# A change to a kernel

A Trainium2 kernel in raw Bass. Each change is traced through the code before it is run; then its result is given, and at the end why.

## The inputs

From the reference program:

~~~python
D_MODEL = 2048
BATCH = 1
SEQ = 256
DEPTH = 1
POOL_WIDTH = D_MODEL // 2
POOL_WINDOWS = (2, 4, 8, 16)
N_POOL_GROUPS = len(POOL_WINDOWS)
POOL_GROUP = POOL_WIDTH // N_POOL_GROUPS
N_Q_HEADS = 16
N_KV_HEADS = 4
GROUP = N_Q_HEADS // N_KV_HEADS
HEAD_DIM = D_MODEL // N_Q_HEADS
NSA_WIDTH = N_Q_HEADS * HEAD_DIM
KV_WIDTH = N_KV_HEADS * HEAD_DIM
CMP_BLOCK = 32
CMP_STRIDE = 16
CMP_HIDDEN = 2 * HEAD_DIM
SEL_BLOCK = 64
N_SEL = 16
WINDOW = 512
Q_BLOCK = 128
ROPE_THETA = 10000.0
EPS = 1e-6
NEG = -1e30
FORCE = 1e6
N_BRANCHES = 2
IN_SPLITS = (POOL_WIDTH, POOL_WIDTH, NSA_WIDTH, KV_WIDTH, KV_WIDTH, KV_WIDTH, KV_WIDTH,
             KV_WIDTH, KV_WIDTH, NSA_WIDTH, 3 * N_Q_HEADS)
D_IN = sum(IN_SPLITS)
HEAD_DIM_2 = 128
N_HEADS_A = D_MODEL // 256
N_KV_A = max(1, N_HEADS_A // 4)
N_HEADS_B = D_MODEL // 256
GRID_W = 64
NA_ROWS = 8
NA_COLS = 16
ROPE_AXIS_DIM = HEAD_DIM_2 // 2
D_FF = -(-(8 * D_MODEL) // (3 * 256)) * 256
NORM_EPS = 1e-6
def setup_inputs(seed=0):
    out = dict(first_inputs(seed))
    for name, value in second_inputs(seed + 1).items():
        if name != "x":
            out[name + "_2"] = value
    return out
def setup_inputs(seed=0):
    import zlib
    import numpy as np
    out = dict(_drawn_inputs(seed))
    spreads = {}
    factors = {'cmp_pe_k': 8.0,
     'cmp_w1_k': 3.286,
     'cmp_w2_k': 3.148,
     'cmp_pe_v': 7.384,
     'b_merge': 8.0,
     'b_ada_2': 3.214,
     'norm1_w_2': 8.0,
     'q_norm_w_2': 8.0,
     'k_norm_w_2': 8.0,
     'nat_rpb_2': 8.0,
     'norm2_w_2': 3.652}
    for name, (base, spread) in spreads.items():
        noise = np.random.default_rng([zlib.crc32(name.encode()), seed]).standard_normal(out[name].shape)
        drawn = base * np.exp(spread * noise) if base else spread * noise
        out[name] = __import__('jax').numpy.asarray(drawn.astype(out[name].dtype))
    for name, factor in factors.items():
        out[name] = (out[name] * factor).astype(out[name].dtype)
    return out
~~~

## The kernel

This version passes the check below. Parts that the changes do not touch are left out, as marked.

~~~python
from contextlib import ExitStack, contextmanager
import numpy as np
import concourse.bass as bass
from concourse import mybir
ALU = mybir.AluOpType
ACT = mybir.ActivationFunctionType
AX = mybir.AxisListType
F32 = mybir.dt.float32
F32R = mybir.dt.float32r
P = 128
S = 256
TB = S // P
D = 2048
KT = D // P
NC = 512
# ... lines 16 to 27 left out
NQ, NKV = 16, 4
# ... lines 29 to 32 left out
GRID_W, NA_ROWS, NA_COLS = 64, 8, 16
# ... lines 34 to 40 left out
T_K = D // 256
T_H = T_K // 2
T_Q = T_K // 4
PHASES = [
    ("kcvc", 2 * T_K), ("ks", T_K), ("kw", T_K), ("vs", T_K), ("cmp_k", 8), ("vw", T_K), ("cmp_v", 8), ("gbr", 1),
    ("q01", 2 * T_K), ("qup", 6 * T_K), ("nsa", 4 * 3 * T_K),
    ("merge1", 4 * (T_H + T_K)), ("out1", 4 * T_K),
    ("proj2", C_IN2 * T_K), ("gates2", 8 * T_K), ("merge2", 4 * 2 * T_H), ("out2", 4 * T_K),
    ("ff_first", 2 * T_K), ("ff", (FC - 1) * (2 * T_K + 4 * T_Q)), ("ff_last", 4 * T_Q),
]
T0, N_TILES = {}, 0
for _name, _n in PHASES:
    T0[_name] = N_TILES
    N_TILES += _n
CHUNKS = [
    ("kcvc", 2), ("ks", 1), ("kw", 1), ("vs", 1), ("cmp_k", 1), ("vw", 1), ("cmp_v", 1), ("gbr", 1),
    ("q01", 2), ("qup", 6), ("nsa", 12), ("merge1", 8),
    ("out1", 4), ("proj2", C_IN2), ("gates2", 8), ("merge2", 8), ("out2", 4),
    ("ff_first", 2), ("ff", 6 * (FC - 1)), ("ff_last", 4),
# ... lines 60 to 64 left out
ADA_TURN = {"proj": (12, 7), "nsa": (6, 4), "merge1": (18, 2), "proj2": (12, 4)}
# ... lines 66 to 88 left out
        self.sem, self.n, self.local = sem, 0, 0
# ... lines 90 to 101 left out
def build(nc, t):
    ctx = ExitStack()
    with ctx:
        K = 1024
# ... lines 106 to 113 left out
        def sem(name):
            return ctx.enter_context(nc.semaphore(name))
# ... lines 116 to 167 left out
        R = ADA + 20 * K
# ... lines 169 to 176 left out
        x1 = at("x1", R + 40 * K, [P, 4, TB, NC])
        fin1_b = at("fin1_b", R + 32 * K, [P, 4, NC])
        scale1_b = at("scale1_b", R + 16 * K, [P, 4, NC])
        shift1_b = at("shift1_b", R + 24 * K, [P, 4, NC])
        scale2_b = at("scale2_b", R + 8 * K, [P, 4, NC])
        shift2_b = at("shift2_b", R + 16 * K, [P, 4, NC])
        xw = at("xw", R + 56 * K, [P, 4, TB, NC])
        ya_hi = at("ya_hi", R, [P, 2, 4, S], F32R)
        yb_hi = at("yb_hi", R + 12 * K, [P, 2, 4, S], F32R)
        ya_lo = at("ya_lo", R + 56 * K, [P, 2, 4, S], F32R)
        yb_lo = at("yb_lo", R + 64 * K, [P, 2, 4, S], F32R)
        f_hi = at("f_hi", R, [P, 4, S], F32R)
        f_lo = at("f_lo", R + 4 * K, [P, 4, S], F32R)
        acc = at("acc", R + 8 * K, [P, 4, TB, NC])
        f2_hi = at("f2_hi", R + 56 * K, [P, 4, S], F32R)
        f2_lo = at("f2_lo", R + 60 * K, [P, 4, S], F32R)
        f_silu = at("f_silu", R + 24 * K, [P, TB, NC])
        f_act = at("f_act", R + 28 * K, [P, TB, NC])
        final_b = at("final_b", R + 32 * K, [P, 4, NC])
        xn = at("xn", SC, [P, 4, TB, NC])
        squares = at("squares", SC + 16 * K, [P, 2, NC])
        x0 = at("x0", R, [P, 4, TB, NC])
        ckT = at("ckT", SC, [P, 2, NKV, S])
        kbf = at("kbf", SC + 8 * K, [P, CMP_BLOCK, CMP_ROWS])
        kb_hi = at("kb_hi", SC + 16 * K, [P, CMP_BLOCK, CMP_ROWS], F32R)
        kb_lo = at("kb_lo", R, [P, CMP_BLOCK, CMP_ROWS], F32R)
        w2 = at("w2", SC + 8 * K, [P, 2, 2, HD])
        gbT = at("gbT", SC, [3 * NQ, S])
        kcr = at("kcr", SC + 10 * K, [N_CMP, NKV, HD])
        kct = at("kct", SC + 12 * K, [N_CMP, 4, NKV, HALF])
        hdn = at("hdn", SC + 24 * K, [CMP_ROWS, CMP_H])
        hdnT = at("hdnT", SC + 25 * K, [P, 2, 2, CMP_ROWS])
        prob = at("prob", SC, [P, 2, 4, S])
        rt = at("rt", SC, [P, 4, 4, HALF])
        kr1 = at("kr1", SC + 4 * K, [P, TB, 2, HD])
        pt = at("pt", SC + 8 * K, [P, 2, NC])
        qT = at("qT", SC + 12 * K, [P, 4, S])
        gT = at("gT", SC + 16 * K, [P, 4, S])
        qr = at("qr", SC + 20 * K, [P, TB, 4, HD])
        pcT = at("pcT", SC + 20 * K, [N_CMP, 2 * P])
        ot = at("ot", SC + 21 * K, [P, 2 * P])
        vg = at("vg", SC + 24 * K, [P, TB, 2, HD])
        vcg = at("vcg", SC + 26 * K, [N_CMP, HD])
        kT1 = at("kT1", R, [P, 2, S])
        gst1 = at("gst1", R + 2 * K, [P, TB, NC])
        vc = at("vc", R + 6 * K, [N_CMP, NKV, HD])
        band = at("band", R + 8 * K, [P, 4, TB, S])
        mix = at("mix", R + 16 * K, [P, 4, 2, POOL_G])
        poT = at("poT", SC, [P, 8, S])
        ya = at("ya", SC, [P, 4, TB, NC])
        ga = at("ga", SC + 16 * K, [P, TB, NC])
        gb = at("gb", SC + 20 * K, [P, TB, NC])
        ps = ctx.enter_context(nc.psum_tensor("ps", [P, 8, NC], F32))
        def pair(g):
            k = g.slot(2)
            return ps[:, 2 * k:2 * k + 2, :]
        raw_landed = [sem(f"raw_landed{k}") for k in range(RING)]
        hi_done, lo_done, tile_used = sem("hi_done"), sem("lo_done"), sem("tile_used")
        acc_free = sem("acc_free")
        half_done, half_free = sem("half_done"), sem("half_free")
        t_done, t_free = sem("t_done"), sem("t_free")
        ada_landed = [sem(f"ada_landed{k}") for k in range(ADA_RING)]
        ada_used, mod_kept = sem("ada_used"), sem("mod_kept")
        first_in = sem("first_in")
        x_in = [sem(f"x_in{c}") for c in range(4)]
        consts_in, c_in, c_ready = sem("consts_in"), sem("c_in"), sem("c_ready")
        norm_sq, norm_var, norm_std, rstd_ready = sem("norm_sq"), sem("norm_var"), sem("norm_std"), sem("rstd_ready")
        t_hi = sem("t_hi")
        proj_in = sem("proj_in")
        dve_chain, act_chain = sem("dve_chain"), sem("act_chain")
        ck_ready, kb_sum, kb_hi_done, kb_ready = sem("ck_ready"), sem("kb_sum"), sem("kb_hi_done"), sem("kb_ready")
        hdn_ready, hdnT_done, hdnT_ready, w2_in = sem("hdn_ready"), sem("hdnT_done"), sem("hdnT_ready"), sem("w2_in")
        cmp_done, kc_roped, kcT_done, cmp_ready = sem("cmp_done"), sem("kc_roped"), sem("kcT_done"), sem("cmp_ready")
        gbr_turned = sem("gbr_turned")
        band_in, po_done, po_copied, z_done = sem("band_in"), sem("po_done"), sem("po_copied"), sem("z_done")
        y_pool_ready = sem("y_pool_ready")
        scale_in, x1_in, fin_in = sem("scale_in"), sem("x1_in"), sem("fin_in")
        gate_sum, gates_out, gates_back = sem("gate_sum"), sem("gates_out"), sem("gates_back")
# ... lines 255 to 261 stand in the diff
        out_ready, out_done = sem("out_ready"), sem("out_done")
        hss_ready, hstd = sem("hss_ready"), sem("hstd")
        bias_in, bias_used = sem("bias_in"), sem("bias_used")
        class Attention:
            def __init__(self, kind, groups, branches, t_groups):
                self.kind, self.groups, self.br, self.tg = kind, groups, branches, t_groups
                self.q_ready = sem(kind + "_q_ready")
                self.v_ready = sem(kind + "_v_ready")
                self.aux_done = sem(kind + "_aux_done")
                self.aux_free = sem(kind + "_aux_free")
                self.qk_done = sem(kind + "_qk_done")
                self.max_ready = sem(kind + "_max_ready")
                self.exp_done = sem(kind + "_exp_done")
                self.p_ready = sem(kind + "_p_ready")
                self.pv_done = sem(kind + "_pv_done")
                self.o_ready = sem(kind + "_o_ready")
                self.y_hi_done = sem(kind + "_y_hi_done")
                self.y_done = sem(kind + "_y_done")
                self.nh = 4 // branches
                self.units = [(tb, h0) for tb in range(TB) for h0 in range(0, 4, self.nh)]
            def keys(self, tb):
                return P * (tb + 1) if self.kind == "nsa" else S
            def rounds(self, tb):
                if self.kind != "nsa":
                    return [[(0, sb)] for sb in range(TB)]
                return [[(b, 0) for b in range(2)]] if tb == 0 else [[(b, sb) for sb in range(TB)] for b in range(2)]
        nsa = Attention("nsa", NKV, 2, 2 + 2 + 2 * 2 + 2 * 3)
        gqa = Attention("gqa", 2, 1, 2 + 4)
        na = Attention("na", 2, 1, 2 + 2 + 4)
        nsa.fill = (8, 1, 3, 4, 3, 2, 3)
        gqa.fill = (6, 2, 3, 3, 2)
        na.fill = (2, 2, 4, 4, 4)
        nsa.chunks, gqa.chunks, na.chunks = 3, 2, 2
        HALF0 = {"nsa": 0, "gqa": 3 * nsa.groups, "na": 3 * nsa.groups + 2 * gqa.groups}
        TG, n = {}, 0
        for name, k in (("norm1", 8), ("nsa", nsa.tg * nsa.groups), ("pool", 4), ("merged1", 8),
                        ("norm2", 8), ("gqa", gqa.tg * 2), ("na", na.tg * 2), ("merged2", 8),
                        ("norm3", 8), ("ff", 2 * FC)):
            TG[name] = n
            n += k
        TH, n = {}, 0
        for name, k in (("norm1", 8), ("pool", 4), ("merged1", 8), ("norm2", 8), ("merged2", 8), ("norm3", 8),
                        ("ff", 2 * FC)):
            TH[name] = n
            n += k
        ROUNDS = [(0, 0), (1, 0), (0, 1), (1, 1), (2, 0), (2, 1), (3, 0), (3, 1)]
        SUM0, SQ0 = {"norm2": 0, "norm3": 5, "tail": 10}, {"norm2": 0, "norm3": 16, "tail": 24}
        BLOCK0, VAR0, XN0 = {"norm2": 0, "norm3": 1, "tail": 2}, {"norm2": 0, "norm3": 2, "tail": 4}, {"norm2": 0, "norm3": 8}
        MERGED = [(c, tb) for c in range(4) for tb in range(TB)]
        CMP_COL = NC - 2 * HD // 8
        CH_NSA = 80
        def score(k, w):
            return ps[:, 2 + k // 2, (k % 2) * S:(k % 2) * S + w]
        class Fill:
            def __init__(self, k, step, chunk):
                self.k, self.step, self.chunk, self.at = k, step, chunk, 0
            def __call__(self, n):
                for _ in range(n):
                    if self.at % T_K == T_K - 1:
                        self.chunk(self.at // T_K)
                    self.step(self.k + self.at)
                    self.at += 1
        block = ctx.enter_context(nc.Block())
        @block.sync
        def _(sp):
            ws = t["ws"]
            x_chunks = t["x"].rearrange("(b p) (c n) -> c p b n", b=TB, c=4)
            for k in range(RING):
                sp.dma_start(x0[:, k], x_chunks[k]).then_inc(x_in[k], 16)
                sp.dma_start(raw[:, k, :], ws[k]).then_inc(raw_landed[k], 16)
            laps = N_TILES // RING
            with sp.Fori(1, laps) as i:
                for k in range(RING):
                    sp.wait_ge(lo_done, RING * i + (k + 1 - RING))
                    sp.dma_start(raw[:, k, :], ws[RING * i + k]).then_inc(raw_landed[k], 16)
            for tile in range(laps * RING, N_TILES):
                sp.wait_ge(lo_done, tile + 1 - RING)
                sp.dma_start(raw[:, tile % RING, :], ws[tile]).then_inc(raw_landed[tile % RING], 16)
            for tb in range(TB):
                for c in range(4):
                    sp.wait_ge(out_ready, 4 * tb + c + 1)
                    sp.dma_start(t["out"][tb * P:(tb + 1) * P, c * NC:(c + 1) * NC], xn[:, c, tb, :])\
                        .then_inc(out_done, 16)
            sp.wait_ge(out_done, 16 * 4 * TB)
        @block.gpsimd
        def _(pool):
            for dst, name in ((ident, "ident"), (n1T, "n1T")):
                pool.dma_start(dst[:], t[name]).then_inc(first_in, 16)
            for c in range(4):
                pool.wait_ge(x_in[c], 16)
            small = [(trig1, "trig1"), (trigc, "trigc"), (causal, "causal"),
                     (cmask, "cmask"), (cvalid, "cvalid"), (n1T_2, "n1T_2"), (n2T_2, "n2T_2"),
                     (peT, "peT"), (b_adaT, "b_adaT")]
            for dst, name in small:
                pool.dma_start(dst[:], t[name]).then_inc(consts_in, 16)
            assert len(small) == N_CONSTS
            pool.dma_start(cb[:], t["c"].partition_broadcast(P)).then_inc(c_in, 16)
            pool.dma_start(bias_c[:], t["b_merge"][0].partition_broadcast(P)).then_inc(bias_c_in, 16)
            wa = t["wa"]
            def load_ada(k):
                pool.wait_ge(ada_used, (k + (1 - ADA_RING)).n)
                pool.dma_start(ada[:, k.slot(ADA_RING), :], wa[k.n]).then_inc(ada_landed[k.slot(ADA_RING)], 16)
            for k in range(ADA_RING):
                pool.dma_start(ada[:, k, :], wa[k]).then_inc(ada_landed[k], 16)
            early = 3 * ADA_TURN["proj"][0] // ADA_RING + 1
            with pool.Fori(1, early) as i:
                for k in range(ADA_RING):
                    load_ada(At(k, ADA_RING, i))
            pool.wait_ge(kb_ready, 2)
            pool.dma_start(w2[:], t["w2"]).then_inc(w2_in, 16)
            with pool.Fori(early, ADA0["nsa"] // ADA_RING + 1) as i:
                for k in range(ADA_RING):
                    load_ada(At(k, ADA_RING, i))
            def rows_store(n, a, b):
                pool.wait_ge(rows_ready, n)
                pool.dma_start(t["rows"][a:b].rearrange("a (k p) -> (a k) p", p=P), rowsT[0:(b - a) * KT, :])\
                    .then_inc(rows_out, 16)
            def row(n):
                return t["rows"][n].rearrange("(c n) -> c n", c=4).partition_broadcast(P)
            n = ADA_TURN["nsa"][0]
            def nsa_loads(i, at_i):
                for k in range(n):
                    load_ada(at_i(ADA0["nsa"] + ADA_RING + k))
                for c in range(2):
                    pool.wait_ge(gate_sum, 2 * i + c + 1)
                    pool.dma_start(bias_c[:], t["b_merge"][2 * i + c + 1].partition_broadcast(P)).then_inc(bias_c_in, 16)
            with pool.Fori(0, nsa.groups - 1) as i:
                nsa_loads(i, lambda k: At(k, n, i))
            pool.wait_ge(nsa.q_ready, nsa.groups)
            pool.dma_start(band[:], t["band"]).then_inc(band_in, 16)
            pool.wait_ge(nsa.v_ready, nsa.groups)
            pool.dma_start(mix[:], t["mix"]).then_inc(band_in, 16)
            nsa_loads(nsa.groups - 1, lambda k: At(k + n * (nsa.groups - 1)))
            pool.wait_ge(nsa.y_done, len(nsa.units) * nsa.groups + 1)
            pool.dma_start(scale_b[:], t["pool_scale"].partition_broadcast(P)).then_inc(scale_in, 16)
            def gates_load(b, c, used):
                pool.wait_ge(gate_used, used)
                for w, dst in enumerate((ga, gb)):
                    pool.dma_start(dst[:], t["gates"][b, 2 * c + w]).then_inc(gates_back, 16)
            pool.wait_ge(gates_out, 16 * 9)
            n = ADA_TURN["merge1"][0] // 2
            for c in range(4):
                gates_load(0, c, c + 1)
                if c == 0:
                    pool.wait_ge(bias_c_in, 16 * 9)
                    pool.dma_start(trig2[:], t["trig2"]).then_inc(trig2_in, 16)
                    pool.dma_start(qkn[:], t["qkn"].partition_broadcast(P)).then_inc(trig2_in, 16)
                for k in range(n):
# ... lines 410 to 424 stand in the diff
            pool.wait_ge(mod_ready, 2)
            for g in range(2):
                for tb in range(TB):
                    u = TB * g + tb
                    if u:
                        pool.wait_ge(bias_used, u)
                    for half in range(2):
                        tr = 2 * tb + half
                        for h in range(4):
                            pool.dma_start(
                                na_bias[64 * half:64 * half + 64, h, :],
                                t["rpb"][4 * g + h, :, (ROWS - 1 - tr) * GRID_W:(2 * ROWS - 1 - tr) * GRID_W])\
                                .then_inc(bias_in, 16)
                    if u == 1:
                        pool.wait_ge(gates_out, 16 * 11)
                        pool.wait_ge(gqa.y_done, len(gqa.units) * gqa.groups + 1)
                        gates_load(1, 0, 5)
            pool.wait_ge(gates_out, 16 * 17)
            for c in range(1, 4):
                gates_load(1, c, 4 + c + 1)
            rows_store(2, 2, 6)
            pool.wait_ge(rows_out, 32)
            pool.wait_ge(na.y_done, TB * na.groups + 1)
# ... lines 448 to 455 stand in the diff
            chain = Count(act_chain)
            def link(ins):
                chain.on(ins)
                act.wait_ge(act_chain, chain.n)
            def split(k):
                act.wait_ge(raw_landed[k.slot(RING)], k.lap(RING, 16))
                if not (k.i is None and k.base < RING):
                    act.wait_ge(tile_used, (k + (1 - RING)).n)
                act.activation(w_hi[:, k.slot(RING), :], raw[:, k.slot(RING), :], ACT.Copy).then_inc(hi_done, 1)
            def steps(k, n, last=N_TILES):
                for j in range(n):
                    if (k + j).i is not None or (k + j).base + RING < last:
                        split(k + (j + RING))
            def t_copy(r, dst, src=None):
                act.wait_ge(t_done, (r + 1).n)
                act.activation(dst, ps[:, 4 + r.slot(2), :] if src is None else src, ACT.Copy).then_inc(t_free, 1)
            squared = [0]
            def square(c, tb, weighted=False):
                n = squared[0]
                if n >= 2:
                    act.wait_ge(sq_done, n - 1)
                squared[0] += 1
                act.activation(squares[:, n % 2], (xw if weighted else x1)[:, c, tb, :], ACT.Square,
                               accum_out=sums[:, tb, int(weighted), c:c + 1]).then_inc(sq_done, 1)
            def chunk_squares(name, c):
                act.wait_ge(x_sum, SUM0[name] + c + 1)
                for tb in range(TB):
                    square(c, tb)
                if name == "norm2":
                    act.wait_ge(xw_ready, c + 1)
                    for tb in range(TB):
                        square(c, tb, True)
            def last_squares(name, tb):
                act.wait_ge(x_sum, SUM0[name] + 3 + tb + 1)
                square(3, tb)
                if name == "norm2":
                    act.wait_ge(xw_ready, 3 + tb + 1)
                    square(3, tb, True)
            def std(name, tb):
                act.wait_ge(var_ready, VAR0[name] + tb + 1)
                v = inv_rms[:, tb, 0:2 if name == "norm2" else 1]
                act.activation(v, v, ACT.Sqrt).then_inc(std_ready, 1)
            def across(name, kp):
                def round_hi(q):
                    c, tb = ROUNDS[q]
                    r = TG[name] + q
                    act.wait_ge(t_done, r + 1)
                    act.activation(a_hi[:, 4 * c:4 * c + 4, tb * P:(tb + 1) * P],
                                   ps[:, 4 + r % 2, :].rearrange("p (k s) -> p k s", k=4), ACT.Copy).then_inc(t_hi, 1)
                last_squares(name, 0)
                split(At(kp))
                std(name, 0)
                split(At(kp + 1))
                round_hi(0)
                split(At(kp + 2))
                split(At(kp + 3))
                round_hi(1)
                last_squares(name, 1)
                std(name, 1)
                round_hi(2)
                round_hi(3)
                split(At(kp + 4))
                split(At(kp + 5))
                round_hi(4)
                split(At(kp + 6))
                round_hi(5)
                split(At(kp + 7))
                round_hi(6)
                round_hi(7)
                for k in range(kp + 8, kp + 12):
                    split(At(k))
            def attention(a, i, g, tg, k, gc):
                nu = len(a.units)
# ... lines 529 to 533 left out
                def from_halves(dst, c, f):
                    s = [rstd[:, tb:tb + 1] if nsa_ else 1.0 for tb in range(TB)]
                    act.wait_ge(half_done, (hc + c + 1).n)
                    act.activation(dst[:, 0], ps[:, 0, :], f, scale=s[0]).then_inc(half_free, 1)
                    act.wait_ge(tile_used, (k + (c + 1) * T_K).n)
                    act.activation(dst[:, 1], ps[:, 1, :], f, scale=s[1]).then_inc(acc_free, 1)
# ... lines 540 to 589 left out
                for j in range(nu + 1):
                    if j < nu:
                        w = a.keys(a.units[j][0])
                        act.wait_ge(a.max_ready, (u0 + j + 1).n)
                        for row in range(4):
                            e = act.activation(prob[:, j % 2, row, 0:w], score(row, w), ACT.Exp,
                                               bias=nms[:, row:row + 1], scale=1.0 if na_ else SCALE,
                                               accum_out=den[:, row:row + 1])
# ... lines 598 to 611 left out
                    if j:
# ... lines 613 to 621 left out
                        else:
                            act.wait_ge(a.pv_done, (u0 + j + 1).n)
                            dst = yb_hi if na_ else ya_hi
                            act.activation(dst[:, i, :, tb * P:(tb + 1) * P],
# ... lines 626 to 660 left out
            def hidden(n):
                name = ("cmp_k", "cmp_v")[n]
                steps(At(T0[name]), 8)
                act.wait_ge(tile_used, T0[name] + 8)
# ... lines 665 to 683 left out
            act.wait_ge(tile_used, T0["cmp_k"] + 8)
# ... lines 685 to 689 left out
            act.wait_ge(tile_used, T0["gbr"] + 1)
# ... lines 691 to 713 left out
            def rows_copy(n, rows):
                act.wait_ge(rows_turned, n)
                if n > 1:
                    act.wait_ge(rows_out, 16 * (n - 1))
# ... lines 718 to 727 left out
            k = T0["merge1"]
# ... lines 729 to 741 left out
            steps(At(k + T_K), T_H)
            for c in range(1, 4):
                k = T0["merge1"] + c * (T_K + T_H)
# ... lines 745 to 748 left out
                steps(At(k + 6), T_K + T_H - 6)
# ... lines 750 to 763 left out
            out_chunks("out1", "norm2", "proj2", "merged1")
# ... lines 765 to 772 left out
            for c in range(4):
                k = T0["merge2"] + c * 2 * T_H
                if c == 0:
                    steps(At(k), 2 * T_H)
# ... lines 777 to 782 left out
            out_chunks("out2", "norm3", "ff_first", "merged2")
            def act_hi(j, dst):
                for r in range(2):
                    tr = At(TG["ff"] + r + 2 * j.base, 2 * j.per, j.i)
                    act.wait_ge(t_done, (tr + 1).n)
                    act.activation(dst[:, 2 * r:2 * r + 2, :], ps[:, 4 + tr.slot(2), :], ACT.Copy).then_inc(t_hi, 1)
# ... lines 789 to 799 left out
            gate_silu(At(G0["ff_first"]), At(0))
            steps(At(T0["ff_first"] + T_K), T_K)
# ... lines 802 to 821 left out
        def _(dve):
# ... lines 823 to 850 left out
            def rope(src, dst, tmp, trig, bcast):
# ... lines 852 to 855 left out
                chain.on(dve.tensor_tensor(dst[0], tmp[0], tmp[1], ALU.subtract))
                chain.on(dve.tensor_tensor(dst[1], tmp[2], tmp[3], ALU.add))
# ... lines 858 to 860 left out
            def attention(a, i, g, k, gc, ada0=None, kept=None):
# ... lines 862 to 866 left out
                def merge_gate(c):
                    if nsa_ and c:
# ... lines 869 to 874 left out
                        dve.wait_ge(tile_used, (k + (c + 1) * T_K).n)
# ... lines 876 to 883 left out
                else:
# ... lines 885 to 892 left out
                    def rope_k(src, dst):
                        rope((src[:, :, 0:HALF], src[:, :, HALF:HD]), (dst[:, :, 0:HALF], dst[:, :, HALF:HD]),
# ... lines 895 to 902 left out
                    else:
                        q = proj[:, i].rearrange("p t (h d) -> p t h d", h=4)
                        k_ = proj[:, 2, :, i * HD:(i + 1) * HD]
                        for w, (x, dst, n) in enumerate(((q, qr[:], 4), (k_.unsqueeze(2), kr2[:].unsqueeze(2), 1))):
                            s = hss[:, :, 4 * w:4 * w + n]
                            link(dve.tensor_tensor(dst, x, x, ALU.mult))
                            link(dve.tensor_reduce(s, dst, AX.X, ALU.add))
# ... lines 910 to 912 left out
                            link(dve.tensor_tensor(dst, x, s.unsqueeze(3).to_broadcast([P, TB, n, HD]), ALU.mult))
                            link(dve.tensor_tensor(dst, dst, qkn[:, w].unsqueeze(1).unsqueeze(1)
# ... lines 915 to 922 left out
                for j in range(nu + 1):
# ... lines 924 to 979 left out
                    if j:
# ... lines 981 to 983 left out
                        dst = {"nsa": (y_hi, y_lo), "gqa": (ya_hi, ya_lo), "na": (yb_hi, yb_lo)}[a.kind]
                        hi, lo = (d[:, i, h0:h0 + a.nh, tb * P:(tb + 1) * P] for d in dst)
# ... lines 986 to 1029 left out
            def block_sum(n, half):
                src = ckT[:, n].rearrange("p h (m l) -> p h m l", l=CMP_STRIDE)[:, :, half:half + N_CMP, :]
                ls = slice(half * CMP_STRIDE, (half + 1) * CMP_STRIDE)
                dst = kbf[:, ls, :].rearrange("p l (h m) -> p h m l", h=NKV)
                for h in range(NKV):
                    chain.on(dve.tensor_tensor(dst[:, h], src[:, h],
# ... lines 1036 to 1082 left out
            def both(row):
                return row.unsqueeze(1).to_broadcast([P, TB, NC])
# ... lines 1085 to 1099 left out
            def gate_part(blk, c, k, n, g, gate):
                dve.wait_ge(gates_back, 32 * c + 32 * (4 * blk + 1))
                dve.wait_ge(tile_used, k + n)
# ... lines 1103 to 1108 left out
            n = ADA_TURN["merge1"][0] // 2
            for c in range(4):
                k, g = T0["merge1"] + c * (T_K + T_H), G0["merge1"] + 2 * c
                a0, m0 = At(ADA0["merge1"] + n * c), n * (c % 2)
# ... lines 1113 to 1139 left out
                steps(At(k + T_K), T_H, a0 + 6, 3, m0 + 6)
                gate_part(0, c, k, T_K + T_H, g + 1, ga)
                merged_sum(c, g)
                if c % 2:
                    keep_modulation(At(ADA0["merge1"] + n * (c - 1)), 2 * n, At(KEPT0["merge1"] + c // 2))
            dve.wait_ge(x1_in, 32)
# ... lines 1146 to 1163 left out
            def across(name, kc, g, kp, add, spread, spare=lambda n: None):
                shift, which = (shift1_b, 1) if name == "norm2" else (shift2_b, 0)
                def normed(q):
                    c, tb = ROUNDS[q]
                    x = xn[:, c, tb, :]
                    dve.scalar_tensor_tensor(out=x, in0=x, scalar=inv_rms[:, tb, which:which + 1], in1=shift[:, c],
                                             op0=ALU.mult, op1=ALU.add).then_inc(xn_ready, 1)
                def round_lo(q):
                    c, tb = ROUNDS[q]
                    r = TG[name] + q
                    cols = slice(tb * P, (tb + 1) * P)
                    dve.wait_ge(t_hi, TH[name] + q + 1)
                    dve.tensor_tensor(a_lo[:, 4 * c:4 * c + 4, cols], ps[:, 4 + r % 2, :].rearrange("p (k s) -> p k s", k=4),
                                      a_hi[:, 4 * c:4 * c + 4, cols].bitcast(F32), ALU.subtract).then_inc(t_free, 1)
                dve.wait_ge(block_done, BLOCK0[name] + 1)
                add(0)
                variance(name, 0)
                inverse(name, 0)
                normed(0)
                split(At(kp))
                normed(1)
                split(At(kp + 1))
                round_lo(0)
                split(At(kp + 2))
                dve.wait_ge(tile_used, kc + T_K)
                add(1)
                round_lo(1)
                split(At(kp + 3))
                variance(name, 1)
                inverse(name, 1)
                normed(2)
                normed(3)
                spread(3)
                normed(4)
                round_lo(2)
                round_lo(3)
                split(At(kp + 4))
                normed(5)
                split(At(kp + 5))
                normed(6)
                normed(7)
                round_lo(4)
                split(At(kp + 6))
                round_lo(5)
                split(At(kp + 7))
                round_lo(6)
                round_lo(7)
                for n in range(4):
                    split(At(kp + 8 + n))
                    spare(n)
            def weigh(c):
                x = xn[:, c]
                link(dve.tensor_tensor(x, xw[:, c], both(scale1_b[:, c]), ALU.mult))
            def out1_sum(c, tb, g):
                w = slice(0, TB) if tb is None else slice(tb, tb + 1)
                x = x1[:, c, w]
                ins = dve.tensor_tensor(x, pair(g)[:, w], x, ALU.add)
                if tb != 0:
                    ins.then_inc(acc_free, 1)
                    dve.wait_ge(acc_free, g.n + 3)
                else:
                    link(ins)
                dve.sem_inc(x_sum, 1)
                link(dve.tensor_tensor(xw[:, c, w], x, fin1_b[:, c].unsqueeze(1).to_broadcast([P, w.stop - w.start, NC]),
                                       ALU.mult))
                dve.sem_inc(xw_ready, 1)
            for c in range(4):
                k = T0["out1"] + c * T_K
                g = At(G0["out1"] + c)
                if c == 0:
                    steps(At(k), 3)
                    merged_lo("merged1", 6)
                    steps(At(k + 3), 1)
                    merged_lo("merged1", 7)
# ... lines 1238 to 1244 stand in the diff
                    dve.wait_ge(tile_used, k + T_K)
                    if c == 0:
                        dve.wait_ge(fin_in, 16)
                    out1_sum(c, None, g)
            def residual(n):
                if n < TB:
                    dve.tensor_scalar(x1[:, :, n, :], xw[:, :, n, :], inv_rms[:, n, 0:1], None, ALU.mult)
            across("norm2", k, g, T0["proj2"], lambda tb: out1_sum(3, tb, g), weigh, residual)
            def copy_out(c, k, g):
                dve.wait_ge(tile_used, (k + T_K).n)
                dve.tensor_copy(proj[:, c], pair(g)).then_inc(acc_free, 1)
            copy_out(0, At(T0["proj2"]), At(G0["proj2"]))
            n = ADA_TURN["proj2"][0]
            with dve.Fori(0, C_IN2 // 2) as i:
                for c in range(2):
                    k = At(T0["proj2"] + (c + 1) * T_K, 2 * T_K, i)
                    steps(k, T_K, At(ADA0["proj2"] + c * n // 2, n, i), n // 2, c * n // 2)
                    copy_out(2 * i + (c + 1), k, At(G0["proj2"] + (c + 1), 2, i))
                keep_modulation(At(ADA0["proj2"], n, i), n, At(KEPT0["proj2"], 1, i))
            dve.wait_ge(acc_free, G0["gates2"] + 2)
            dve.sem_inc(proj_in, 1)
            dve.wait_ge(trig2_in, 32)
            for n, a in enumerate((gqa, gqa, na, na)):
                attention(a, n % 2, At(n % 2), At(T0["gates2"] + 2 * T_K * n), At(G0["gates2"] + 2 * n))
                if n == 0:
                    modulation_sums(2 * KT, N_ADA)
                    part = mod[:, 4 * KT:5 * KT]
                    link(dve.scalar_tensor_tensor(out=part, in0=part, scalar=1.0, in1=n2T_2[:], op0=ALU.add, op1=ALU.mult))
                    dve.sem_inc(mod_ready, 1)
            for c in range(4):
                k, g = T0["merge2"] + c * 2 * T_H, G0["merge2"] + 2 * c
                if c == 0:
                    steps(At(k), T_H)
                else:
                    steps(At(k), 3)
                    merged_lo("merged2", 2 * c - 2)
                    steps(At(k + 3), 1)
                gate_part(1, c, k, T_H, g, ga)
                steps(At(k + T_H), 1)
                if c:
                    merged_lo("merged2", 2 * c - 1)
                steps(At(k + T_H + 1), T_H - 1)
                gate_part(1, c, k, 2 * T_H, g + 1, gb)
                merged_sum(c, g)
            dve.wait_ge(g_in, 32)
            def out2_sum(c, tb, g):
                w = slice(0, TB) if tb is None else slice(tb, tb + 1)
                n = w.stop - w.start
                x, scaled = x1[:, c, w], gb[:, w]
                ins = dve.tensor_tensor(scaled, pair(g)[:, w], g12[:, 0, c, :].unsqueeze(1).to_broadcast([P, n, NC]), ALU.mult)
                if tb != 0:
                    ins.then_inc(acc_free, 1)
                    dve.wait_ge(acc_free, g.n + 3)
                else:
                    link(ins)
                link(dve.tensor_tensor(x, x, scaled, ALU.add))
                dve.sem_inc(x_sum, 1)
            def spread2(c):
                link(dve.tensor_tensor(xn[:, c], x1[:, c], both(scale2_b[:, c]), ALU.mult))
            for c in range(4):
                k = T0["out2"] + c * T_K
                g = At(G0["out2"] + c)
                if c == 0:
                    steps(At(k), 3)
                    merged_lo("merged2", 6)
                    steps(At(k + 3), 1)
                    merged_lo("merged2", 7)
# ... lines 1312 to 1318 stand in the diff
                    dve.wait_ge(tile_used, k + T_K)
                    out2_sum(c, None, g)
            def clear(n):
                chain.on(dve.memset(acc[:, n], 0.0))
            across("norm3", k, g, T0["ff_first"], lambda tb: out2_sum(3, tb, g), spread2, clear)
            dve.wait_ge(dve_chain, chain.n)
            per = 2 * T_K + 4 * T_Q
            def act_lo(j, hi, lo):
                for r in range(2):
                    tr = At(TG["ff"] + r + 2 * j.base, 2 * j.per, j.i)
                    h = At(TH["ff"] + r + 2 * j.base, 2 * j.per, j.i)
                    dve.wait_ge(t_hi, (h + 1).n)
                    dve.tensor_tensor(lo[:, 2 * r:2 * r + 2, :], ps[:, 4 + tr.slot(2), :],
                                      hi[:, 2 * r:2 * r + 2, :].bitcast(F32), ALU.subtract).then_inc(t_free, 1)
            def gated(k, g):
                dve.wait_ge(acc_free, (g + 3).n)
                dve.wait_ge(tile_used, (k + 2 * T_K).n)
                dve.tensor_tensor(f_act[:], pair(g + 1), f_silu[:], ALU.mult).then_inc(acc_free, 1)
                dve.wait_ge(acc_free, (g + 4).n)
                dve.sem_inc(act_ready, 1)
            def ff_chunk(k, g, j):
                steps(k, 2)
                act_lo(j + -1, f_hi, f_lo)
                steps(k + 2, 2 * T_K - 2)
                gated(k, g)
            def down(k, g, c0, c1):
                for c in range(c0, c1):
                    steps(k + c * T_Q, T_Q)
                    dve.wait_ge(tile_used, (k + (c + 1) * T_Q).n)
                    dve.tensor_tensor(acc[:, c], pair(g + c), acc[:, c], ALU.add).then_inc(acc_free, 1)
            k = At(T0["ff_first"])
            steps(k + T_K, T_K)
            gated(k, At(G0["ff_first"]))
            with dve.Fori(1, FC - 1) as j:
                k, g = At(T0["ff"] - per, per, j), At(G0["ff"] - 6, 6, j)
                ff_chunk(k, g, At(0, 1, j))
                down(k + 2 * T_K, g + 2, 0, 4)
            k, g = At(T0["ff"] + (FC - 2) * per), At(G0["ff"] + (FC - 2) * 6)
            ff_chunk(k, g, At(FC - 1))
            down(k + 2 * T_K, g + 2, 0, 2)
            act_lo(At(FC - 1), f2_hi, f2_lo)
            down(k + 2 * T_K, g + 2, 2, 4)
            dve.wait_ge(fin_in, 32)
            k, g = T0["ff_last"], G0["ff_last"]
            def g2(c, n=TB):
                return g12[:, 1, c, :].unsqueeze(1).to_broadcast([P, n, NC])
            def early_sum(c, part):
                if part == 0:
                    link(dve.tensor_tensor(acc[:, c], acc[:, c], g2(c), ALU.mult))
                else:
                    link(dve.tensor_tensor(x1[:, c], x1[:, c], acc[:, c], ALU.add))
            def hand_back(c):
                dve.wait_ge(tile_used, k + (c + 1) * T_Q)
                dve.tensor_tensor(acc[:, c], pair(At(g + c)), acc[:, c], ALU.add).then_inc(acc_free, 1)
            dve.wait_ge(acc_free, g + 2)
            early_sum(2, 0)
            early_sum(2, 1)
            steps(At(k), 1)
            early_sum(3, 0)
            steps(At(k + 1), 1)
            hand_back(0)
            early_sum(3, 1)
            steps(At(k + 2), 2)
            hand_back(1)
            for c in range(2):
                dve.wait_ge(acc_free, g + c + 3)
                early_sum(c, 0)
                early_sum(c, 1)
                dve.sem_inc(x_sum, 1)
            def last_sums(tb):
                for c in range(2, 4):
                    if tb:
                        dve.wait_ge(tile_used, k + (c + 1) * T_Q)
# ... lines 1392 to 1394 left out
                    link(dve.tensor_tensor(x1[:, c, tb], x1[:, c, tb], acc[:, c, tb], ALU.add))
                    dve.sem_inc(x_sum, 1)
            def finish(tb, c):
                dve.scalar_tensor_tensor(out=xn[:, c, tb, :], in0=x1[:, c, tb, :], scalar=inv_rms[:, tb, 0:1],
# ... lines 1399 to 1412 left out
        def _(pe):
            def tile(k, out, n, of, hi, lo, kts=2, rows=P, blocks=TB, width=NC):
# ... lines 1415 to 1424 left out
                mm.then_inc(tile_used, 1)
# ... lines 1426 to 1454 left out
            def across(name, kc, gc, ko):
# ... lines 1456 to 1468 left out
                for j in range(RING, T_K):
                    half_tile(kc + j, pair(gc), j, T_K, ah, al, 1).then_inc(tile_used, 1)
# ... lines 1471 to 1480 left out
                for j in range(RING):
                    if j % 2 == 0:
                        round_in(2 + j // 2)
                    half_tile(ko + j, pair(go), j, T_K, ah, al, 1).then_inc(tile_used, 1)
# ... lines 1485 to 1494 left out
            def attention(a, i, g, tg, k, gc):
# ... lines 1496 to 1501 left out
                def gate_tile(x):
# ... lines 1503 to 1505 left out
                    for tb in range(TB):
# ... lines 1507 to 1519 left out
                        if tb == 1:
                            mm.then_inc(tile_used, 1)
# ... lines 1522 to 1671 left out
            mm.then_inc(tile_used, 1)
# ... lines 1673 to 1717 left out
            k, g = At(T0["merge1"]), At(G0["merge1"])
# ... lines 1719 to 1758 left out
            gemm(k + T_K, g + 1, part(yp_hi), part(yp_lo), T_H)
            for c in range(1, 4):
                k, g = At(T0["merge1"] + c * (T_K + T_H)), At(G0["merge1"] + 2 * c)
# ... lines 1762 to 1766 left out
                gemm(k + T_K, g + 1, part(yp_hi), part(yp_lo), T_H)
            out_first("merged1", 0, T0["out1"], G0["out1"])
            for c in range(1, 3):
                gemm(At(T0["out1"] + c * T_K), At(G0["out1"] + c), ah, al, T_K)
            across("norm2", At(T0["out1"] + 3 * T_K), At(G0["out1"] + 3), At(T0["proj2"]))
# ... lines 1772 to 1784 left out
            for c in range(4):
                k, g = At(T0["merge2"] + c * 2 * T_H), At(G0["merge2"] + 2 * c)
                pe.wait_ge(acc_free, (g + 1).n)
                for j in range(T_H):
                    tile(k + j, pair(g), j, T_H, part4(ya_hi), part4(ya_lo))
# ... lines 1790 to 1792 left out
                for j in range(T_H):
                    tile(k + T_H + j, pair(g + 1), j, T_H, part4(yb_hi), part4(yb_lo))
                    if c and j == 0:
                        merged_turn("merged2", 1, 2 * c - 1)
            out_first("merged2", 1, T0["out2"], G0["out2"])
            for c in range(1, 3):
                gemm(At(T0["out2"] + c * T_K), At(G0["out2"] + c), ah, al, T_K)
            across("norm3", At(T0["out2"] + 3 * T_K), At(G0["out2"] + 3), At(T0["ff_first"]))
# ... lines 1801 to 1821 left out
            gemm(At(T0["ff_first"] + T_K), At(G0["ff_first"] + 1), ah, al, T_K)
# ... lines 1823 to 1834 left out
            for tb in range(TB):
                for c in range(2, 4):
                    if tb == 0:
                        pe.wait_ge(acc_free, (g + (c + 1)).n)
                    for j in range(T_Q):
                        mm = half_tile(k + (c * T_Q + j), pair(g + c), j, T_Q, part(f2_hi), part(f2_lo), tb)
                        if tb:
                            mm.then_inc(tile_used, 1)
# ... lines 1843 to 1849 left out
def constants():
# ... lines 1851 to 1857 left out
    row, col = (pos // GRID_W).astype(f), (pos % GRID_W).astype(f)
    ang2 = np.concatenate([row[:, None] * inv2[None], col[:, None] * inv2[None]], axis=-1)
# ... lines 1860 to 1940 left out
~~~

## The check

Each version is built for the chip and then run in the instruction-level simulator with its race detector on. The run must end, and the outputs must be finite and agree with the reference within bounds. A version can fail by a data race, a semaphore race, a deadlock, NaN or inf, wrong values, a read of memory that it has not written, or a refusal by the build. The simulator fills memory that was never written with NaN and refuses most reads of bytes that still belong to an earlier tile. The race detector takes semaphore waits and drains, with what follows from them, as order. Queue order serves between TensorE's matmuls and transposes, except in the row-tile case below; on another engine it does not order a compute instruction's write after an earlier compute instruction's read, whatever the distance. It also counts as data races, when nothing orders them, two engines on one PSUM bank and 32-partition quadrant, reads included; two matmuls from different row tiles of one tiling mode into one bank and quadrant; and two Pool instructions in which different Q7 cores both read or both write the same 16 partitions, the cores being counted from each operand's start partition. A wait on an engine's compute instruction covers its earlier compute instructions. Most reads of SBUF or PSUM bytes last written under another tensor's name are refused, padding included.

## Change 1, to the kernel above

~~~diff
--- before.py
+++ after.py
@@ -255,7 +255,7 @@
         bias_c_in, gate_used, trig2_in = sem("bias_c_in"), sem("gate_used"), sem("trig2_in")
         merged_ready = sem("merged_ready")
         mod_ready, rows_turned, rows_ready = sem("mod_ready"), sem("rows_turned"), sem("rows_ready")
-        rows_out, rows_in, g_in = sem("rows_out"), sem("rows_in"), sem("g_in")
+        rows_out, rows_in, scale1_in, g_in = sem("rows_out"), sem("rows_in"), sem("scale1_in"), sem("g_in")
         block_done, x_sum, xw_ready, sq_done = sem("block_done"), sem("x_sum"), sem("xw_ready"), sem("sq_done")
         var_ready, std_ready, xn_ready = sem("var_ready"), sem("std_ready"), sem("xn_ready")
         act_ready = sem("act_ready")
@@ -410,15 +410,17 @@
                     load_ada(At(ADA0["merge1"] + ADA_RING + n * c + k))
                 if c == 0:
                     rows_store(1, 0, 2)
-            pool.wait_ge(tile_used, T0["merge1"] + T_K + T_H)
-            for tb in range(TB):
-                pool.dma_start(x1[:, :, tb, :], t["x"][tb * P:(tb + 1) * P, :].rearrange("p (c n) -> p c n", c=4))\
-                    .then_inc(x1_in, 16)
+                    pool.wait_ge(tile_used, T0["merge1"] + T_K + T_H)
+                    for tb in range(TB):
+                        pool.dma_start(x1[:, :, tb, :], t["x"][tb * P:(tb + 1) * P, :].rearrange("p (c n) -> p c n", c=4))\
+                            .then_inc(x1_in, 16)
+                if c == 1:
+                    pool.wait_ge(rows_out, 16)
+                    pool.dma_start(scale1_b[:], row(1)).then_inc(scale1_in, 16)
             pool.wait_ge(tile_used, T0["out1"])
             pool.dma_start(fin1_b[:], t["final_norm_w"].partition_broadcast(P)).then_inc(fin_in, 16)
-            pool.wait_ge(rows_out, 16)
-            for dst, n in ((scale1_b, 1), (shift1_b, 0)):
-                pool.dma_start(dst[:], row(n)).then_inc(rows_in, 16)
+            pool.wait_ge(tile_used, T0["out1"] + T_K)
+            pool.dma_start(shift1_b[:], row(0)).then_inc(rows_in, 16)
             with pool.Fori((ADA0["proj2"] + ADA_RING) // ADA_RING, 2 * N_ADA // ADA_RING) as i:
                 for k in range(ADA_RING):
                     load_ada(At(k, ADA_RING, i))
@@ -448,8 +450,10 @@
             for n, part in enumerate((2, 5)):
                 pool.dma_start(g12[:, n], row(part)).then_inc(g_in, 16)
             pool.wait_ge(tile_used, T0["out2"])
-            for dst, n in ((scale2_b, 4), (shift2_b, 3)):
-                pool.dma_start(dst[:], row(n)).then_inc(rows_in, 16)
+            pool.dma_start(scale2_b[:], row(4)).then_inc(rows_in, 16)
+            pool.wait_ge(tile_used, T0["out2"] + T_K)
+            pool.dma_start(shift2_b[:], row(3)).then_inc(rows_in, 16)
+            pool.wait_ge(tile_used, T0["ff_first"] + 2 * T_K)
             pool.dma_start(final_b[:], t["final_w"].partition_broadcast(P)).then_inc(fin_in, 16)
         @block.scalar
         def _(act):
@@ -1238,7 +1242,9 @@
                 else:
                     steps(At(k), RING)
                     if c == 1:
-                        dve.wait_ge(rows_in, 32)
+                        dve.wait_ge(scale1_in, 16)
+                    if c == 3:
+                        dve.wait_ge(rows_in, 16)
                     weigh(c - 1)
                 if c < 3:
                     steps(At(k + RING), T_K - RING)
@@ -1312,7 +1318,9 @@
                 else:
                     steps(At(k), RING)
                     if c == 1:
-                        dve.wait_ge(rows_in, 64)
+                        dve.wait_ge(rows_in, 32)
+                    if c == 3:
+                        dve.wait_ge(rows_in, 48)
                     spread2(c - 1)
                 if c < 3:
                     steps(At(k + RING), T_K - RING)
~~~

### Trace

1. The hunks in order.
 - Semaphores: `scale1_in` is added.
 - Pool, merge1: the two `x1` loads (R+40K to R+56K) move into the `c == 0` pass. A `c == 1` branch waits `rows_out` and loads `scale1_b` (R+16K to R+24K) on `scale1_in`.
 - Pool, out1: `shift1_b` (R+24K to R+32K) waits one chunk later and goes alone on `rows_in`.
 - Pool, out2: `scale2_b` (R+8K to R+16K) and `shift2_b` (R+16K to R+24K) both stay on `rows_in`, with a `tile_used` wait between them. `final_b` (R+32K to R+40K) gets a new wait.
 - Vector, out1: waits `scale1_in` 16 at c = 1 and `rows_in` 16 at c = 3.
 - Vector, out2: waits `rows_in` 32 at c = 1 and 48 at c = 3.

2. Moved `x1` loads. T_K = 8, T_H = 4, n = 9. Can Pool's new position close a cycle? At c = 0 Pool issues the nine `load_ada` calls and `rows_store(1, 0, 2)`, then waits `tile_used >= T0["merge1"] + 12`. Everything chunk 0 needs from Pool is issued before that, the gates and ada tiles included. The next Pool action is `gates_load(0, 1, 2)`, needed only by chunk 1. PE reaches the twelfth tile of chunk 0 without it. No cycle shows. `x1_in` still totals 32 for `dve.wait_ge(x1_in, 32)`.

3. Bytes of `x1`. The wait value is the one the old code used, but the loads may now run while chunks 1 to 3 execute. The old value also named only the end of chunk 0's second gemm, and PE reads before that are covered, since matmuls complete in order and `mm.then_inc(tile_used, 1)` fires on completion. Readers on other engines in R+40K to R+56K would be in the layout lines 169 to 176, which are left out. Nothing printed puts one there.

4. `scale1_b` early, in the bytes of `mix`. Who still reads `mix` (R+16K, 4*2*256*4 = 8 KiB)? It feeds the pool mixing, whose result `yp_hi`/`yp_lo` is an operand of `gemm(k + T_K, g + 1, part(yp_hi), part(yp_lo), T_H)`. Pool has passed `tile_used` for that gemm at c = 0, so those reads are over. Could the attention or pool operands that chunks 1 to 3 still read sit there? Their declarations are left out. Their size is 16*256*4 = 16 KiB for each of two attention parts and 8*256*4 = 8 KiB for each of two pool parts, 48 KiB. If all lie in the 72 KiB from R, removing `x1` (16 KiB) and `mix` (8 KiB) leaves exactly 48 KiB, a layout consistent with the new load. `yb_hi` (R+12K to R+20K) belongs to the later attention.

5. Source of `scale1_b`. `rows_store(1, 0, 2)` writes DRAM rows 0 and 1 with `rows_out` += 16. The load follows `pool.wait_ge(rows_out, 16)`. Only that store has been issued by then: the second is after the proj2 section. Row 0 for `shift1_b` is covered by the same wait, earlier in Pool's stream.

6. Vector in out1. At c = 1 `weigh(0)` reads `scale1_b` after `scale1_in` 16; at c = 2, 3 and in `spread(3)` the same wait serves. `scale1_in` has exactly one increment source, so 16 means all landed. `shift1_b` is first read in `normed(0)` inside `across("norm2", ...)`, after `dve.wait_ge(rows_in, 16)` at c = 3. The next `rows_in` load is `scale2_b`, behind `na.y_done` and `tile_used >= T0["out2"]`, both of which need vector work after that wait. So 16 can be met only by `shift1_b`.

7. Does the later issue of `shift1_b` block anything? It needs chunk 0 of out1 finished; that chunk uses `fin1_b`, issued before it. Vector wants `shift1_b` only at c = 3. The proj2 ada loads come after it in Pool, and their consumers come after out1. Closed.

8. `rows_in` in out2. The count is 16 on entry. Pool then runs:
 `pool.dma_start(scale2_b[:], row(4)).then_inc(rows_in, 16)`
 `pool.wait_ge(tile_used, T0["out2"] + T_K)`
 `pool.dma_start(shift2_b[:], row(3)).then_inc(rows_in, 16)`.
 Vector at c = 1 runs `steps(At(k), RING)`, then `dve.wait_ge(rows_in, 32)`, then `spread2(0)` reading `scale2_b`. Must `scale2_b` be complete when 32 is reached? Only if `shift2_b` cannot contribute before.

9. Is there an order? Pool's wait is on PE finishing the eighth out2 tile, not on `scale2_b`. PE's chunk 0 reads neither buffer. Vector's splits for that chunk precede its c = 1 wait, so PE can finish chunk 0 and Pool can issue `shift2_b` while vector is still in `steps(At(k), RING)`. Nothing makes the issue of `shift2_b` follow vector's wait for 32, nor the completion of `scale2_b`. With both in flight, 16 + 10 from `scale2_b` + 6 from `shift2_b` = 32, and the wait passes with part of `scale2_b` missing. The Trainium skill's page "DMA: Bandwidth & Descriptors" states this case: two DMAs in flight sharing a semaphore let the later one's early engine completions fill the count, and being on one queue does not order them. The old code waited for 64, the sum of everything issued, which was immune.

10. Does the eight-tile distance close it? It makes early passage improbable in time, but it is no semaphore order. The detector accepts waits and what follows from them, and here the wait for 32 can be met by different increments. The 48 wait at c = 3 is the full total and is sound for `shift2_b`.

11. The same structure in out1 (scale waited at c = 1, shift issued after chunk 0) has its own `scale1_in`; out2 has no such separation.

12. `final_b`. The wait `T0["ff_first"] + 16` is reached by PE without `final_b`; `dve.wait_ge(fin_in, 32)` is after the ff chunks. `fin1_b` in those bytes was last read in out1. `fin_in` 16 was waited before, so 32 is unambiguous. No cycle.

13. Weighing. The moved loads close except for bytes declared in left-out lines, where the sizes fit. The fault that stands on printed lines is the intermediate wait `dve.wait_ge(rows_in, 32)`, with the `shift2_b` increments unordered against it. A resulting early read of `scale2_b` would be a consequence of that same wait. The forecast is a semaphore race on `rows_in` in out2. The remaining doubt is whether the detector treats successive Pool DMAs' increments as ordered.

Verdict before the run: it fails with a semaphore race (chance of passing: 17 in 100).

### Result

The version failed with a semaphore race.

~~~text
SemaphoreRace: DVE (I-5057) waits for semaphore $165 rows_in >= 32, which can be met by Pool (I-615) (incremented it to 32) and also by Pool (I-617) (incremented it to 48): on hardware the wait may pass after either.
~~~

## Trying a fix

Steps 8 and 9 found this fault: I-5057 is Vector's wait for 32, I-615 the `scale2_b` load reaching 32, I-617 the `shift2_b` load reaching 48. The two loads need separate counts; `scale1_in`, long settled at 16, can carry `scale2_b` without another semaphore.

~~~diff
--- before.py
+++ after.py
@@ -451,5 +451,5 @@
                 pool.dma_start(g12[:, n], row(part)).then_inc(g_in, 16)
             pool.wait_ge(tile_used, T0["out2"])
-            pool.dma_start(scale2_b[:], row(4)).then_inc(rows_in, 16)
+            pool.dma_start(scale2_b[:], row(4)).then_inc(scale1_in, 16)
             pool.wait_ge(tile_used, T0["out2"] + T_K)
             pool.dma_start(shift2_b[:], row(3)).then_inc(rows_in, 16)
@@ -1319,7 +1319,7 @@
                     steps(At(k), RING)
                     if c == 1:
+                        dve.wait_ge(scale1_in, 32)
+                    if c == 3:
                         dve.wait_ge(rows_in, 32)
-                    if c == 3:
-                        dve.wait_ge(rows_in, 48)
                     spread2(c - 1)
                 if c < 3:
~~~

Each semaphore now has one load per stage: `scale1_in` reaches 16 and 32, `rows_in` reaches 16 and 32. Each second load is issued behind out2's `tile_used` wait, which needs Vector splits that follow the waits for 16, so no wait can be met by another load. No semaphore is added. The remaining risk is a hidden data race from the earlier `x1` or `scale1_b` loads, whose neighbouring buffers are declared in left-out lines. Chance of passing: 83 in 100.

The patched version passed the check.

The run confirms that separate counts for `scale2_b` and `shift2_b` end the race, and that nothing else in the change fails the check; the patched version was not run on a chip. It cures the fault: each wait for 32 is the sum of that semaphore's two loads. No load moves, so no overlap is given up. The cost is a name: `scale1_in` now also counts `scale2_b`.

## Why change 1 failed

The rule comes from the Trainium skill's page "DMA: Bandwidth & Descriptors": DMAs in flight on one semaphore can fill each other's counts, since up to 16 engines finish independently. An increment that a wait does not count, and that could stand in for a counted one, is safe only if ordered after the wait or after the counted increments. Before the change each wait on `rows_in` asked for the sum of all its loads up to that stage. By that page a chip could read `scale2_b` partly unloaded (not run).

The trace in hindsight. The forecast of a semaphore race was right, and steps 8 and 9 decided it. The run confirms step 10's view that eight tiles of distance are no order, and answers step 13's doubt: successive Pool DMAs' increments are not taken as ordered. Steps 3 and 4 rested on left-out declarations. The patched version keeps the early `x1` and `scale1_b` loads and passes, so the check does not object to them.

To carry over. When a wait for the total of several DMAs on one semaphore is split into earlier waits, check for each intermediate value that the next DMA on it is issued only after that wait has passed or after the counted DMAs have landed; a wait on another engine's progress that depends on neither does not give this.
